# A change to a kernel

A Trainium2 kernel in Tile. Each change is traced through the code before it is run; then its result is given, and at the end why.

## The inputs

From the reference program:

~~~python
D_MODEL = 1024
BATCH = 1
SEQ = 512
DEPTH = 2
N_A_LAYERS = (DEPTH + 1) // 2
N_B_LAYERS = DEPTH - N_A_LAYERS
GDN_HEADS = 8
GDN_HEAD_DIM = 128
GDN_WIDTH = GDN_HEADS * GDN_HEAD_DIM
GDN_CONV = 4
GDN_CHUNK = 64
NSA_HEADS = 16
NSA_GROUPS = 4
NSA_HPG = NSA_HEADS // NSA_GROUPS
NSA_HEAD_DIM = 64
NSA_WIDTH = NSA_HEADS * NSA_HEAD_DIM
CMP_BLOCK = 32
CMP_STRIDE = 16
CMP_HIDDEN = 2 * NSA_HEAD_DIM
SEL_BLOCK = 64
TOP_N = 16
WINDOW = 512
Q_BLOCK = 128
N_BRANCHES = 3
N_KV_PARTS = 2 * N_BRANCHES
REL_BUCKETS = 32
REL_MAX_DIST = 128
MOE_GROUPS = 4
MOE_EXPERTS_PER_GROUP = 4
MOE_EXPERTS = MOE_GROUPS * MOE_EXPERTS_PER_GROUP
MOE_TOP_K = 2
MOE_HIDDEN = 256
DEEPNORM_ALPHA = (2 * DEPTH) ** 0.25
DEEPNORM_BETA = (8 * DEPTH) ** -0.25
LN_EPS = 1e-5
NORM_EPS = 1e-6
NEG_INF = -1e30
CHUNK = 64
EPS = 1e-6
NEG_INF_2 = -1e30
N_BRANCH = 3
BR_WIDTH = 512
SGU_BLOCK = 128
SGU_GROUPS = 8
SGU_GROUP_DIM = BR_WIDTH // SGU_GROUPS
MLA_HEADS = 8
MLA_NOPE = 64
MLA_ROPE = 32
MLA_V = 64
def setup_inputs(seed=0):
    out = dict(first_inputs(seed))
    for name, value in second_inputs(seed + 1).items():
        if name != "x":
            out[name + "_2"] = value
    return out
def setup_inputs(seed=0):
    import zlib
    import numpy as np
    out = dict(_drawn_inputs(seed))
    spreads = {}
    factors = {'gdn_norm_w': 6.586,
     'cmp_k_pos': 8.0,
     'cmp_v_pos': 2.831,
     'moe_b_grp': 3.454,
     'moe_b_rt': 6.01,
     'sgu_ln_b_2': 4.929,
     'mla_q_norm_g_2': 4.828,
     'mla_kv_norm_g_2': 3.101}
    for name, (base, spread) in spreads.items():
        noise = np.random.default_rng([zlib.crc32(name.encode()), seed]).standard_normal(out[name].shape)
        drawn = base * np.exp(spread * noise) if base else spread * noise
        out[name] = jnp.asarray(drawn.astype(out[name].dtype))
    for name, factor in factors.items():
        out[name] = (out[name] * factor).astype(out[name].dtype)
    return out
~~~

## The kernel

This version passes the check below. Parts that the changes do not touch are left out, as marked.

~~~python
import math
from contextlib import ExitStack, contextmanager
import ml_dtypes
import numpy as np
import concourse.bass as bass
import concourse.tile as tile
from concourse import mybir
from concourse._compat import with_exitstack
F32 = mybir.dt.float32
F32R = mybir.dt.float32r
BF = mybir.dt.bfloat16
I32 = mybir.dt.int32
# ... lines 13 to 17 left out
D = 1024
# ... lines 19 to 52 left out
class Net:
    def __init__(self, ctx, tc, I, out, dbg):
# ... lines 55 to 58 left out
        self.lnp = ctx.enter_context(tc.tile_pool(name="lnp", bufs=1))
# ... lines 60 to 186 left out
def gdn(net, xt, aside):
# ... lines 188 to 191 left out
    with ExitStack() as cx:
# ... lines 193 to 217 left out
        with ExitStack() as c1:
# ... lines 219 to 226 left out
            net.split(wabh, wabl, wab)
            XN = p1.tile([128, 32, 64], F32, name="XN")
            A67 = p1.tile([128, 32, 96], F32, name="A67")
            G.memset(XT, 0.0)
            G.memset(XN, 0.0)
            ab = net.psum("br")
            for k in range(8):
                net.mm3(ab[:16], wabh[:, k * 16:k * 16 + 16], wabl[:, k * 16:k * 16 + 16], xh[:, k], xl[:, k],
                        k == 0, k == 7)
            abs_ = p1.tile([16, T], F32, name="abs_")
            V.tensor_copy(abs_, ab[:16])
            tp = net.psum("tp", (128, 4, 128))
            for t in range(NT):
                PE.transpose(tp[:, t, :16], abs_[:, t * 128:t * 128 + 128], net.ident[:16, :16])
            v3 = lambda n: st[n].rearrange("p (t h) -> p t h", h=8)
            bc = lambda a: a.unsqueeze(1).to_broadcast([128, 4, 8])
            V.tensor_tensor(v3("g"), tp[:, :, 0:8], bc(row[:, 128:136]), op=OP.add)
            V.scalar_tensor_tensor(st["t0"], st["g"], -1.0, st["g"], op0=OP.mult, op1=OP.max)
            S.activation(v3("beta"), tp[:, :, 8:16], AF.Tanh, scale=0.5)
            S.activation(st["t0"], st["t0"], AF.Exp, scale=-1.0)
            ea = gp.tile([128, 8], F32, name="ea")
            S.activation(ea, row[:, 136:144], AF.Exp)
            S.activation(st["t0"], st["t0"], AF.Ln, bias=1.0)
            V.tensor_scalar(st["beta"], st["beta"], 0.5, 0.5, op0=OP.mult, op1=OP.add)
            V.scalar_tensor_tensor(st["g"], st["g"], 0.0, st["t0"], op0=OP.max, op1=OP.add)
            V.scalar_tensor_tensor(v3("g"), v3("g"), -1.0, bc(ea), op0=OP.mult, op1=OP.mult)
            gps = net.psum("br")
            PE.matmul(gps[:, :32], lhsT=net.c["triu"], rhs=st["g"], start=True, stop=True)
            V.tensor_copy(st["gc"], gps[:, :32])
            tg = net.psum("tp", (128, 4, 128))
            PE.transpose(tg[:32, 0], st["gc"], net.ident)
            gct = gp.tile([32, 128], F32, name="gct")
            V.tensor_copy(gct, tg[:32, 0])
            nc.scalar.dma_start(gcd.rearrange("t h s -> (t h) s"), gct)
            S.activation(st["eg"], st["gc"], AF.Exp)
            def conv_silu(c, ps, dst, eng):
                acc = pz.tile([128, T], F32, name="acc", tag="acc", bufs=2)
                th = pz.tile([128, T], F32, name="th", tag="th", bufs=2)
                S.activation(acc, ps, AF.Copy, scale=cw[:, c * 4 + 3:c * 4 + 4])
                for j in range(1, 4):
                    V.scalar_tensor_tensor(acc[:, j:], ps[:, :T - j], cw[:, c * 4 + 3 - j:c * 4 + 4 - j],
                                           acc[:, j:], op0=OP.mult, op1=OP.add)
                S.activation(th, acc, AF.Tanh, scale=0.5)
                if eng is V:
                    V.scalar_tensor_tensor(dst, th, 1.0, acc, op0=OP.add, op1=OP.mult)
                else:
                    S.activation(th, th, AF.Copy, bias=1.0)
                    G.tensor_tensor(dst, th, acc, op=OP.mult)
            sq = p1.tile([128, 128], F32, name="sq")
            def inv_norm(i, h, key, out):
                def evac(b, m, tp):
                    for t in range(NT):
                        S.activation(sq, tp[:, t], AF.Square, accum_out=st[key][:, t * 8 + h:t * 8 + h + 1])
                net.transpose_tile(lambda t: kq[:, h, i, t * 128:t * 128 + 128], NT, evac)
                V.tensor_scalar(st["t1"][:, h::8], st[key][:, h::8], 4e-6, None, op0=OP.add)
                net.rpow(out[:, h::8], st["t1"][:, h::8])
            def k_head(h):
                inv_norm(0, h, "ssk", st["abk"])
                c = lambda n: st[n][:, h::8]
                V.scalar_tensor_tensor(c("vb"), c("beta"), 0.5, c("abk"), op0=OP.mult, op1=OP.mult)
                V.tensor_tensor(c("abk"), c("abk"), c("abk"), op=OP.mult)
                V.tensor_tensor(c("abk"), c("abk"), c("beta"), op=OP.mult)
                V.scalar_tensor_tensor(c("nb"), c("abk"), -1.0, c("eg"), op0=OP.mult, op1=OP.mult)
                R = p1.tile([128, NT, 128], F32, name="R", tag="R", bufs=2)
                nc.scalar.dma_start(R, gcd[:, h].partition_broadcast(128))
                d1 = p1.tile([128, NT, 128], F32, name="d1", tag="d1", bufs=2)
                V.tensor_tensor(d1, c("gc").unsqueeze(2).to_broadcast([128, NT, 128]), R, op=OP.subtract)
                G.tensor_tensor(d1, d1, net.c["m_a"].unsqueeze(1).to_broadcast([128, NT, 128]), op=OP.add)
                S.activation(d1, d1, AF.Exp)
                A = p1.tile([128, NT, 128], F32, name="A", tag="A", bufs=2)
                kk = net.psum("br", (128, NT, 128))
                for t in range(NT):
                    ts = slice(t * 128, t * 128 + 128)
                    PE.matmul(kk[:, t], lhsT=kq[:, h, 0, ts], rhs=kq[:, h, 0, ts], start=True, stop=True)
                for t in range(NT):
                    V.scalar_tensor_tensor(A[:, t], kk[:, t], st["abk"][:, t * 8 + h:t * 8 + h + 1], d1[:, t],
                                           op0=OP.mult, op1=OP.mult)
                for b in range(4):
                    s = slice(b * 32, b * 32 + 32)
                    nc.scalar.dma_start(AD[b, :, h].rearrange("t r j -> r t j"), A[s, :, s])
# ... lines 307 to 318 stand in the diff
                V.tensor_scalar(c("rqs"), c("rqs"), 128.0 ** -0.5, None, op0=OP.mult)
                V.scalar_tensor_tensor(c("rq2"), c("rqs"), 1.0 / 128.0, c("rqs"), op0=OP.mult, op1=OP.mult)
# ... lines 321 to 328 stand in the diff
            gate(1)
            AS = p1.tile([128, 32, 32], F32, name="AS")
            nc.scalar.dma_start(AS, AD.rearrange("b t h r j -> (b t h) r j"))
            X = p1.tile([128, 32, 32], F32, name="X")
            G.memset(X, 0.0)
            G.memset(X.rearrange("p r c -> p (r c)")[:, ::33], 1.0)
            tmp = p1.tile([128, 256], F32, name="tmp")
            for j in range(31):
                n, m = 31 - j, j + 1
                tv = tmp[:, :n * m].rearrange("p (n m) -> p n m", m=m)
                V.tensor_tensor(tv, AS[:, j + 1:, j:j + 1].to_broadcast([128, n, m]),
                                X[:, j:j + 1, :m].to_broadcast([128, n, m]), op=OP.mult)
                V.tensor_tensor(X[:, j + 1:, :m], X[:, j + 1:, :m], tv, op=OP.subtract)
            Xt = AS
            V.tensor_copy(Xt, X.rearrange("p r c -> p c r"))
            nc.scalar.dma_start(XD.rearrange("b h r c -> (b h) r c"), X)
            nc.scalar.dma_start(XTD.rearrange("b h r c -> (b h) r c"), Xt)
            for b in range(4):
                s = slice(b * 32, b * 32 + 32)
                nc.scalar.dma_start(XT[s, :, s], XTD[b].rearrange("h r c -> r h c"))
# ... lines 349 to 355 stand in the diff
                p = net.psum("br", (128, 8, 32))
                for h in range(8):
                    th = t * 8 + h
                    for i in range(2):
                        a, b = slice(64 * i, 64 * i + 32), slice(64 * i + 32, 64 * i + 64)
                        PE.matmul(p[a, h], lhsT=A67[b, th, 64:96], rhs=XT[b, th, b], start=True, stop=True)
                for i in range(2):
                    a = slice(64 * i, 64 * i + 32)
                    net.copy(W6[a], p[a])
                p = net.psum("br", (128, 8, 32))
                for h in range(8):
                    th = t * 8 + h
                    for i in range(2):
                        a = slice(64 * i, 64 * i + 32)
                        PE.matmul(p[a, h], lhsT=XN[a, th, 0:32], rhs=W6[a, h], start=True, stop=True)
                    PE.matmul(p[32:64, h], lhsT=W6[0:32, h], rhs=XN[0:32, th, 0:32], start=True, stop=True)
                for i in range(2):
                    a, b = slice(64 * i, 64 * i + 32), slice(64 * i + 32, 64 * i + 64)
                    S.activation(XT[a, hs, b], p[a], AF.Copy, scale=-1.0)
                V.tensor_scalar(XN[32:64, hs, 0:32], p[32:64], -1.0, None, op0=OP.mult)
                W7 = p1.tile([64, 8, 64], F32, name="W7", tag="W7")
                p = net.psum("br", (128, 8, 64))
                for h in range(8):
                    th = t * 8 + h
                    PE.matmul(p[:64, h], lhsT=A67[64:128, th, 0:64], rhs=XT[64:128, th, 64:128], start=True, stop=True)
                net.copy(W7, p[:64])
                p = net.psum("br", (128, 8, 64))
                for h in range(8):
                    th = t * 8 + h
                    PE.matmul(p[:64, h], lhsT=XN[:64, th, 0:64], rhs=W7[:, h], start=True, stop=True)
                S.activation(XT[:64, hs, 64:128], p[:64], AF.Copy, scale=-1.0)
# ... lines 387 to 392 stand in the diff
                        c = st["vb"][:, t * 8 + m:t * 8 + m + 1]
                        if t % 2:
                            S.activation(vs[:, t], tp[:, t], AF.Copy, scale=c)
                        else:
                            V.tensor_scalar(vs[:, t], tp[:, t], c, None, op0=OP.mult)
                net.transpose_tile(lambda t: vt[:, t * 128:t * 128 + 128], NT, evac)
                if m % 2:
# ... lines 400 to 405 stand in the diff
            net.phase(mm=2, tp=2, o=2, br=2)
            p3 = c2.enter_context(tc.tile_pool(name="gdn3", bufs=1))
            def prep(t):
                ts = slice(t * 128, t * 128 + 128)
                hs = slice(t * 8, t * 8 + 8)
                t2 = lambda n: p3.tile([128, 8, 128], F32, name=n, tag=n, bufs=2)
                R = t2("R")
                nc.sync.dma_start(R, gcd[t].rearrange("h s -> (h s)").partition_broadcast(128))
                d2 = t2("d2")
                for h in range(8):
                    V.scalar_tensor_tensor(d2[:, h], R[:, h], st["gc"][:, t * 8 + h:t * 8 + h + 1], net.c["m_b"],
                                           op0=OP.subtract, op1=OP.min)
                S.activation(d2, d2, AF.Exp)
                ek = p3.tile([128, 8], F32, name="ek", tag="ek", bufs=2)
                ed = p3.tile([128, 8], F32, name="ed", tag="ed", bufs=2)
                V.tensor_tensor(ek, R[:, :, 127], st["gc"][:, hs], op=OP.subtract)
                S.activation(ek, ek, AF.Exp)
                S.activation(ed, R[:, :, 127], AF.Exp)
                if t:
                    S.activation(R, R, AF.Exp)
                    V.tensor_tensor(R, kq[:, :, 1, ts], R, op=OP.mult)
                for b in range(2):
                    qk = net.psum("br")
                    for j in range(4):
                        h = b * 4 + j
                        PE.matmul(qk[:, j * 128:j * 128 + 128], lhsT=kq[:, h, 0, ts], rhs=kq[:, h, 1, ts], start=True, stop=True)
                    dv = d2[:, b * 4:b * 4 + 4].rearrange("p h c -> p (h c)")
                    V.tensor_tensor(dv, qk, dv, op=OP.mult)
                kd = None
                if t < NT - 1:
                    kd = t2("kd")
                    def k_evac(b, m, tp):
                        for j in range(m):
                            c = ek[:, b + j:b + j + 1]
                            if j % 2:
                                S.activation(kd[:, b + j], tp[:, j], AF.Copy, scale=c)
                            else:
                                V.tensor_scalar(kd[:, b + j], tp[:, j], c, None, op0=OP.mult)
                    net.transpose_tile(lambda h: kq[:, h, 0, ts], 8, k_evac)
                vp = t2("vp")
                nc.sync.dma_start(vp.rearrange("p h e -> p (h e)"), vd[ts])
                return R, d2, ed, kd, vp
            def state(t, R, d2, ed, kd, vp):
                so = p3.tile([128, 8], F32, name="so", tag="so", bufs=2)
                ops = []
                for b in range(2):
                    hb = slice(b * 4, b * 4 + 4)
                    ts = slice(t * 128, t * 128 + 128)
                    if t:
                        ks = net.psum()
                        for j in range(4):
                            PE.matmul(ks[:, j * 128:j * 128 + 128], lhsT=kq[:, b * 4 + j, 0, ts], rhs=St[:, b * 4 + j], start=True, stop=True)
                        for j in range(4):
                            h = b * 4 + j
                            V.scalar_tensor_tensor(vp[:, h], ks[:, j * 128:j * 128 + 128], st["nb"][:, t * 8 + h:t * 8 + h + 1],
                                                   vp[:, h], op0=OP.mult, op1=OP.add)
                    wp = net.psum()
                    for j in range(4):
                        h = b * 4 + j
                        PE.matmul(wp[:, j * 128:j * 128 + 128], lhsT=XT[:, t * 8 + h], rhs=vp[:, h], start=True, stop=True)
                    ws = p3.tile([128, 4, 128], F32, name="ws", tag="ws", bufs=2)
                    net.copy(ws.rearrange("p h e -> p (h e)"), wp)
                    op_ = net.psum("o", (128, 4, 128))
                    ops.append(op_)
                    for j in range(4):
                        h = b * 4 + j
                        if t:
                            PE.matmul(op_[:, j], lhsT=R[:, h], rhs=St[:, h], start=True, stop=False)
                        PE.matmul(op_[:, j], lhsT=d2[:, h], rhs=ws[:, j], start=not t, stop=True)
                    if t < NT - 1:
                        sp = net.psum("br")
                        for j in range(4):
                            PE.matmul(sp[:, j * 128:j * 128 + 128], lhsT=kd[:, b * 4 + j], rhs=ws[:, j], start=True, stop=True)
                        if t:
                            for j in range(4):
                                h = b * 4 + j
                                V.scalar_tensor_tensor(St[:, h], St[:, h], ed[:, h:h + 1], sp[:, j * 128:j * 128 + 128],
                                                       op0=OP.mult, op1=OP.add)
                        else:
                            net.copy(St[:, hb].rearrange("p h e -> p (h e)"), sp)
                    sq = p3.tile([128, 128], F32, name="sq", tag="sq")
# ... lines 487 to 515 left out
            for t in range(NT):
                ys.append(scaled(t, *state(t, *a)))
# ... lines 518 to 562 left out
def mix_out(net, l, chunks, yh, yl, resid, rp, done):
# ... lines 564 to 566 left out
    for t in range(NT):
        r = rp.tile([128, D], F32, name="r", tag="r", bufs=NT)
        nc.gpsimd.dma_start(r, resid(t))
        rt.append(r)
        stt.append(net.lnp.tile([128, 2, 6], F32, name="bst", tag="bst", bufs=4))
# ... lines 572 to 581 left out
class Moe:
    def __init__(self, net, cx, l):
        self.net, self.l, self.Y = net, l, net.Y
        nc, tc = net.nc, net.tc
        self.mp = mp = cx.enter_context(tc.tile_pool(name="moe", bufs=1))
# ... lines 587 to 603 left out
    def route(self, t, h):
# ... lines 605 to 616 left out
        self.h.append(h)
        if t == NT - 1:
            self.dispatch()
    def dispatch(self):
# ... lines 621 to 624 left out
        def s(*n, d=F32):
            name = f"q{len(self.small)}"
            self.small.append(name)
# ... lines 628 to 774 left out
    def experts(self):
# ... lines 776 to 789 left out
        def up(e, xh, xl, steps):
            pg = net.psum()
            for c in range(4):
# ... lines 793 to 795 left out
                if steps:
                    steps.pop(0)()
# ... lines 798 to 801 left out
        def down(e, hh, hl):
# ... lines 803 to 813 left out
            scat.append(sc)
        n = self.net.I[f"m_w{self.l}"].shape[0]
        with net.longer(*self.places()):
# ... lines 817 to 822 left out
            for e in range(n):
                steps = list(hs[e - 1][2]) if e else []
                if e < n - 1:
                    x.append(operand(e + 1, 8, "xe", self.xr[(e + 1) % XR]))
                    steps += x[e + 1][2]
                rows(e + XR)
                hs.append(up(e, *x[e][:2], steps))
# ... lines 830 to 833 left out
    def combine(self, done):
# ... lines 835 to 839 left out
        for t, r in enumerate(self.h):
            y = []
            for k in range(2):
                y.append(mp.tile([128, D], F32, name="yk", tag=("yo", "hT")[k], bufs=2))
# ... lines 844 to 874 left out
def _prep_nsa(i, a):
# ... lines 876 to 883 left out
    for n in "kv":
        w1.append(i[f"cmp_{n}_w1"].reshape(2, 8, 128, 128).transpose(0, 2, 1, 3).reshape(2, 128, RING))
        w2.append(i[f"cmp_{n}_w2"])
        p = i[f"cmp_{n}_pos"].T
        ps.append(np.concatenate([p, np.concatenate([p[:, 1:], np.zeros((64, 1), p.dtype)], 1)], 0))
# ... lines 889 to 947 left out
def nsa(net, xt):
# ... lines 949 to 952 left out
    with ExitStack() as cx:
# ... lines 954 to 964 left out
        with ExitStack() as c1:
# ... lines 966 to 975 left out
            for i in range(2):
# ... lines 977 to 980 left out
                Xs.append(X)
# ... lines 982 to 1020 left out
            def k_evac(m, ps):
                net.copy(kT[:, m], ps)
                if m % 2:
                    hids.append(compress(m // 2))
# ... lines 1025 to 1037 left out
        with ExitStack() as c2:
            p2 = c2.enter_context(tc.tile_pool(name="nsa2", bufs=1))
            oT = p2.tile([128, 8, T], F32, name="oT")
            def queries(g):
                qs = []
                def evac(m, ps):
                    for u in range(2):
# ... lines 1045 to 1048 left out
                        qs.append(q)
# ... lines 1050 to 1052 left out
            for g in range(4):
                qs = nq
                ks = []
                for i in range(2):
# ... lines 1057 to 1063 left out
                    ks.append((kh, kl))
# ... lines 1065 to 1093 left out
                for pr in range(2):
# ... lines 1095 to 1099 left out
                    for br in range(2):
                        kh, kl = ks[br]
                        PTs = []
                        for u in range(2):
# ... lines 1104 to 1108 left out
                            PTs.append(softmax_t(net, p2, score, tbs[u],
# ... lines 1110 to 1159 left out
class Second:
# ... lines 1161 to 1180 left out
    def run(self, done):
# ... lines 1182 to 1187 left out
        with ExitStack() as cx:
            bp = cx.enter_context(tc.tile_pool(name="sec", bufs=1))
# ... lines 1190 to 1198 left out
            def branch(n, p, y, emit, tag="br"):
                ths = []
                def g_evac(m, ps):
                    th = bp.tile([128, T], F32, name="gth", tag="th", bufs=2)
                    S.activation(th, ps, AF.Tanh, scale=0.5, bias=gb[:, n * 8 + 2 * p + m:n * 8 + 2 * p + m + 1])
                    ths.append(th)
# ... lines 1205 to 1209 left out
            vt = bp.tile([128, NT, T], F32, name="vt", tag="vt")
# ... lines 1211 to 1213 left out
            with ExitStack() as c0:
# ... lines 1215 to 1275 left out
                def keys(m):
# ... lines 1277 to 1285 left out
                    net.copy(vt[:, m], ps)
# ... lines 1287 to 1345 left out
            with ExitStack() as c2:
                ap = c2.enter_context(tc.tile_pool(name="att", bufs=1))
                def pv_pair(PTs, vt, p, i, yf):
                    o = net.psum()
                    for jt in range(NT):
                        for u_ in range(2):
                            h = 2 * p + u_
                            PE.matmul(o[u_ * 64:u_ * 64 + 64, jt * 128:], lhsT=vt[:, jt, h * 64:h * 64 + 64],
# ... lines 1354 to 1360 left out
                def banded(p):
                    ops = []
                    def evac(m, ps):
                        for u_ in range(2):
                            us = slice(u_ * 64, u_ * 64 + 64)
                            if m == 0:
# ... lines 1367 to 1369 left out
                                ops.append(a)
# ... lines 1371 to 1381 left out
                for p in range(4):
                    PTs = []
                    for u_ in range(2):
# ... lines 1385 to 1389 left out
                        PTs.append(softmax_t(net, ap, score, mask, scale=96 ** -0.5))
                    pv_pair(PTs, vt, p, 0, yf)
# ... lines 1392 to 1396 left out
                vt = bp.tile([128, NT, T], F32, name="vt", tag="vt")
                nc.sync.dma_start(vt, vd)
                yf = bp.tile([128, 4, T], F32, name="yf", tag="yf")
                for p in range(4):
# ... lines 1401 to 1403 left out
                    for u_ in range(2):
# ... lines 1405 to 1411 left out
                        PTs.append(softmax_t(net, ap, score, tb))
                    if p < 3:
                        nq = banded(p + 1)
                    pv_pair(PTs, vt, p, 1, yf)
# ... lines 1416 to 1419 left out
            with ExitStack() as c3:
                mp = c3.enter_context(tc.tile_pool(name="mrg", bufs=1))
# ... lines 1422 to 1435 left out
                for t in range(NT):
                    rt.append(mp.tile([128, D], F32, name="r", tag="r", bufs=NT))
                    sst.append(net.lnp.tile([128, 2], F32, name="ss2", tag="ss2", bufs=4))
# ... lines 1439 to 1521 left out
~~~

## The check

Each version is built for the chip and then run in the instruction-level simulator with its race detector on. The run must end, and the outputs must be finite and agree with the reference within bounds. A version can fail by a data race, a semaphore race, a deadlock, NaN or inf, wrong values, a read of memory that it has not written, or a refusal by the build. The simulator fills memory that was never written with NaN and refuses most reads of bytes that still belong to an earlier tile. Tile gives a tile its slot at its first write; tiles of one tag take their slots in the order in which the code first writes them, while other ready work may be reordered; a deadlock over slots is found when the kernel is built. The race detector takes semaphore waits and drains, with what follows from them, as order. Queue order serves between TensorE's matmuls and transposes, except in the row-tile case below; on another engine it does not order a compute instruction's write after an earlier compute instruction's read, whatever the distance. It also counts as data races, when nothing orders them, two engines on one PSUM bank and 32-partition quadrant, reads included; two matmuls from different row tiles of one tiling mode into one bank and quadrant; and two Pool instructions in which different Q7 cores both read or both write the same 16 partitions, the cores being counted from each operand's start partition. A wait on an engine's compute instruction covers its earlier compute instructions. Most reads of SBUF or PSUM bytes last written under another tensor's name are refused, padding included.

## Change 1, to the kernel above

~~~diff
--- before.py
+++ after.py
@@ -307,12 +307,15 @@
                 S.copy(A67[64:128, h::8, 0:64], A[64:128, :, 0:64])
                 G.tensor_copy(A67[32:64, h::8, 64:96], A[32:64, :, 0:32])
                 G.tensor_copy(A67[96:128, h::8, 64:96], A[96:128, :, 64:96])
+            late = []
+            def later(f, lag):
+                late.append(f)
+                while len(late) > lag:
+                    late.pop(0)()
             def k_evac(m, ps):
                 conv_silu(m, ps, kq[:, m, 0], V)
-                if m:
-                    k_head(m - 1)
+                later(lambda: k_head(m), 2)
             net.proj_t([w[j] for j in range(8)], xh, xl, k_evac)
-            k_head(7)
             def q_head(h):
                 inv_norm(1, h, "ssq", st["rqs"])
                 c = lambda n: st[n][:, h::8]
@@ -321,8 +324,7 @@
             def q_pairs(a, b):
                 def evac(m, ps):
                     conv_silu(8 + 2 * a + m, ps, kq[:, 2 * a + m, 1], G)
-                    if a + m:
-                        q_head(2 * a + m - 1)
+                    later(lambda: q_head(2 * a + m), 4)
                 net.proj_t([w[8 + j] for j in range(2 * a, 2 * b)], xh, xl, evac)
             q_pairs(0, 1)
             gate(0)
@@ -349,7 +351,6 @@
                 if b < 3:
                     nc.scalar.dma_start(XN[s, :, (b % 2) * 32:(b % 2) * 32 + 32], XD[b].rearrange("h r c -> r h c"))
             q_pairs(1, 4)
-            q_head(7)
             def invert(t):
                 hs = slice(t * 8, t * 8 + 8)
                 W6 = p1.tile([128, 8, 32], F32, name="W6", tag="W6")
@@ -387,6 +388,8 @@
             def v_evac(m, ps):
                 vt = p1.tile([128, T], F32, name="vt", tag="R", bufs=2)
                 conv_silu(16 + m, ps, vt, V)
+                later(lambda: v_head(m, vt), 1)
+            def v_head(m, vt):
                 vs = p1.tile([128, NT, 128], F32, name="vs", tag="d1", bufs=2)
                 def evac(b, n, tp):
                     for t in range(n):
@@ -400,6 +403,7 @@
                     invert(m // 2)
                 nc.scalar.dma_start(vd.rearrange("(t p) c -> p t c", p=128)[:, :, m * 128:m * 128 + 128], vs)
             net.proj_t([w[16 + j] for j in range(8)], xh, xl, v_evac)
+            later(lambda: None, 1)
             gate(2)
             net.dump("kq", kq.rearrange("p a b c -> p (a b c)"))
         with ExitStack() as c2:
~~~

### Trace

1. The diff, hunk by hunk.
 - Hunk 1 adds the list `late` and the function `later(f, lag)`. `k_evac` now queues `k_head(m)` with lag 2 where it called `k_head(m - 1)`, and the closing `k_head(7)` goes. Touched: the order of the writes to `AD`, `A67`, `st["abk"]`, `st["vb"]`, `st["nb"]`, and tags R, d1, A.
 - Hunk 2: the evac in `q_pairs` queues `q_head(2 * a + m)` with lag 4. Touched: `st["ssq"]`, `st["rqs"]`, `st["rq2"]`.
 - Hunk 3 removes `q_head(7)` after `q_pairs(1, 4)`.
 - Hunk 4 splits `v_evac`: the conv stays, and the rest becomes `v_head(m, vt)` with lag 1. Touched: tag R (`vt`), tag d1 (`vs`), `vd`, `invert`.
 - Hunk 5 adds `later(lambda: None, 1)` after the v projection.

2. Closures first. Does `lambda: k_head(m)` see a later `m`? The `m` is a parameter of `k_evac`, so each call has its own binding. In `q_pairs`, `a` and `m` are parameters of the enclosing calls. `v_head` receives `m` and `vt` through its lambda, made in a call of `v_evac` with its own `vt`. Late binding does no harm here.

3. Run the k projection: `net.proj_t([w[j] for j in range(8)], xh, xl, k_evac)` gives m = 0 to 7.
 - m = 0: `late` = [k0], length 1, nothing runs.
 - m = 1: [k0, k1], length 2, not above 2, nothing runs.
 - m = 2: length 3, k0 runs and [k1, k2] stays.
 - m = 5: k3 runs, [k4, k5] stays.
 - m = 7: k5 runs, [k6, k7] stays.
 After the projection, `k_head(6)` and `k_head(7)` have not run. The removed line `k_head(7)` was what emptied the pipeline at this point, and no flush takes its place.

4. Continue with `q_pairs(0, 1)`. Its weights are `range(0, 2)`, so m = 0 and 1. Does its `later` call empty the two k heads?
 - m = 0: `late` = [k6, k7, q0], length 3, lag 4, `3 > 4` is false.
 - m = 1: [k6, k7, q0, q1], length 4, `4 > 4` is false.
 Nothing runs. Then come `gate(0)` and `gate(1)`. The body of `gate` is left out; `late` and `later` are names that this diff introduces, and the diff does not show `gate` altered to use them. So on the printed lines k6 and k7 are still queued after `gate(1)`.

5. What reads the products of k6 and k7 next? After `gate(1)`:
 `nc.scalar.dma_start(AS, AD.rearrange("b t h r j -> (b t h) r j"))`.
 This covers all of `AD`: 4 values of b, 4 of t, 8 of h, which is 128 rows of 32 by 32. The only printed writes of `AD` are in `k_head`: `nc.scalar.dma_start(AD[b, :, h].rearrange("t r j -> r t j"), A[s, :, s])`, one head each. With heads 0 to 5 done, 4 x 4 x 6 = 96 rows are written. The 4 x 4 x 2 = 32 rows of h = 6 and 7 are not.
 Could the scheduler move the later writes ahead of this load? Dependencies follow trace order: the load is traced first, so the later writes of heads 6 and 7 form a write after read on it. They must stay behind the load.

6. Could those rows hold anything valid from elsewhere? `N_A_LAYERS` is (2 + 1) // 2 = 1, so the printed configuration has no earlier `gdn` layer to leave values. The allocation of `AD` is in left-out lines, and no printed line fills it. The 32 rows are never written at the moment of the load, and the simulator holds NaN there.

7. Follow the bytes on. `V.tensor_tensor(tv, AS[:, j + 1:, j:j + 1]..., X[:, j:j + 1, :m]..., op=OP.mult)` at j = 0 takes 31 values of `AS` per partition, so on the partitions of heads 6 and 7 (p % 8 = 6 or 7) `tmp` is NaN, and the subtract puts NaN into `X` rows 1 to 31. At j = 15 and j = 30 the same partitions stay poisoned. `X` and its transpose go to `XD` and `XTD`, then into `XT` and `XN`, then to the matmul with `lhsT=XT[:, t * 8 + h]`. So even if the load itself were let through, the output would not be finite.

8. When do k6 and k7 run at last? In `q_pairs(1, 4)`, m = 0 makes length 5, and k6 runs. m = 1 runs k7, m = 2 to 5 run q0 to q3, and [q4, q5, q6, q7] stays. Their `AD` writes are then useless, since `AS` is not loaded again. Their `A67` writes are still ahead of the first `invert`, so `A67` is complete when read.

9. The v phase. v_evac(0) queues v0, length 5 with lag 1: q4, q5, q6, q7 run and [v0] stays. That covers the removed `q_head(7)`; the readers of `rqs` and `rq2` are not in the printed lines, but every q head is traced within the first v trip.
 Tag R has two slots: `vt`0 is written, `vt`1 is written, `v_head(0)` reads `vt`0, then `vt`2 takes that slot. At trip 4, `vt`4 is first written after `v_head(2)` has been traced. No cycle arises. At m = 7 v6 runs; the final `later(lambda: None, 1)` makes [v7, None], v7 runs, and `invert(3)` with it. `vd` is complete before `prep` reads it.

10. Engine and PSUM side: the moved calls keep the operands and engines of `k_head`, `q_head` and the old evac body, so legality per instruction does not change. The tags R, d1 and A are allocated and released inside one head call, except `vt`, closed in step 9.

11. Weighing. The slot order, the q flush and the v flush hold. The k flush does not: the lag of 4 in `q_pairs(0, 1)` leaves `k_head(6)` and `k_head(7)` queued past the load of `AS`, so a quarter of `AD` is read before any write, on every schedule. NaN in the outputs would be the consequence of the same read, later on. The forecast is a read of memory that was never written, met at the `AS` load or its first use.

Verdict before the run: it reads memory that it has not written, or goes out of bounds (chance of passing: 3 in 100).

### Result

The version produced NaN or inf.

~~~text
NonfiniteError: AD_176 has 32768 nan elements, 25%
~~~

## Trying a fix

Steps 3 to 5 found it: the lag of 4 keeps k6 and k7 queued past the `AS` load. The message's 32768 elements are step 5's 32 rows times 1024, 25% of `AD`'s 131072. Both heads must be traced first; a lag of 2 drains exactly them.

~~~diff
--- before.py
+++ after.py
@@ -325,5 +325,5 @@
                 def evac(m, ps):
                     conv_silu(8 + 2 * a + m, ps, kq[:, 2 * a + m, 1], G)
-                    later(lambda: q_head(2 * a + m), 4)
+                    later(lambda: q_head(2 * a + m), 2)
                 net.proj_t([w[8 + j] for j in range(2 * a, 2 * b)], xh, xl, evac)
             q_pairs(0, 1)
~~~

In `q_pairs(0, 1)` m = 0 makes the queue three long and runs k6; m = 1 runs k7, leaving q0 and q1. All 128 rows of `AD` are then written before the load. `q_pairs(1, 4)` leaves q6 and q7, and the first v trip runs both. The slot order of tags R and d1 stays as in step 9. The remaining risk is a reader of `rqs` or a phase change in left-out lines, which looks small. Chance of passing: 90 in 100.

The patched version passed the check.

The patched version passed, which confirms that draining k6 and k7 ahead of the `AS` load is enough; it was not run on a chip. The patch cures the fault. It gives up the lag of 4: in `q_pairs(1, 4)`, each q head that runs trails its conv by two calls. A drain of the two k heads between `q_pairs(0, 1)` and `gate(0)` is another place, and would leave that lag alone. The later readers of `rqs` stand in left-out lines; the pass shows only that the check found no fault there.

## Why change 1 failed

Two rules decide. By the check, memory never written holds NaN. Dependencies follow the order in which the code is traced, so a load takes only what was traced before it. Before the change the last `k_evac` ran `k_head(6)`, and the closing `k_head(7)` stood directly after the k projection; together they had all of `AD` written ahead of the load.

A chip would be harmed too (not run): by the code the load would take whatever bytes DRAM held for heads 6 and 7, and their writes follow it.

The trace in hindsight. Steps 3 to 5 decided it, and they hold. The run reported NaN, where step 11 and the verdict had forecast a read of memory never written; both describe the same event.

Step 4 rested on the left-out `gate` body and step 6 on the left-out allocation of `AD`. The share of NaN elements supports both, since it is what two missing heads out of eight give. Steps 9 and 10 named no second fault. The patched version passed with the v phase of the change untouched, which agrees with them, though its q heads run with a shorter lag than the one that step 9 traced.

To carry over. When calls are deferred through a queue with a lag, list what is still queued at each read of what those calls write, and recount wherever a phase changes the lag. Every call whose writes that read takes must have run by then, through a flush or through a lag that has let it out.
